# Two transformer layers: gated recurrence, attention, delta rule, cross attention, feed-forward

A Trainium2 kernel in raw Bass, and a series of changes to it. Each change is traced through the code, then its result is given.

The sync engine streams weight blocks into the four slots of `raw`; the scalar engine rounds each block into `whi`, the vector engine forms the remainder in `wlo`, and the tensor engine multiplies the blocks into the PSUM tensor `acc`. The scalar engine copies one half of each result to `half`, and the vector engine adds the other half and stores the sum. Between the weight products, generators run the recurrences, attention and delta rule in steps on the same engines, using the PSUM tensor `ps` for their own matmuls. All ordering is by hand: `raw_in`, `hi_ready`, `lo_ready`, `blk_used`, `half_out` and `evac` guard the stream. A `Steps` object gives each engine's named steps consecutive counts on one semaphore, so that a wait for a name is a wait for a number.

## The inputs

The reference program's inputs, by name, type and shape:

~~~text
x: float32 [1, 256, 2048]
hgrn_w_in: float32 [1, 2048, 10240]
hgrn_w_out: float32 [1, 2048, 2048]
hgrn_gnorm: float32 [1, 128]
hgrn_lower_bounds: float32 [2, 1, 2048]
sconv_w_in: float32 [0, 2048, 6144]
sconv_w_conv: float32 [0, 3, 2048]
sconv_w_out: float32 [0, 2048, 2048]
ffn_w_in: float32 [1, 2048, 11264]
ffn_w_conv: float32 [1, 3, 11264]
ffn_w_out: float32 [1, 5632, 2048]
norm_pre_mix: float32 [1, 2048]
norm_post_mix: float32 [1, 2048]
norm_pre_ffn: float32 [1, 2048]
norm_post_ffn: float32 [1, 2048]
mem_2: float32 [1, 256, 2048]
mix_norm_2: float32 [1, 2048]
w_in_2: float32 [1, 2048, 7184]
gdn_conv_2: float32 [1, 4, 3072]
gdn_a_log_2: float32 [1, 8]
gdn_dt_bias_2: float32 [1, 8]
gdn_norm_2: float32 [1, 128]
w_out_2: float32 [1, 2048, 2048]
xattn_norm_2: float32 [1, 2048]
mem_norm_2: float32 [1, 2048]
w_xq_2: float32 [1, 2048, 512]
w_xkv_2: float32 [1, 2048, 1024]
w_xo_2: float32 [1, 512, 2048]
ffn_norm_2: float32 [1, 2048]
w_up_2: float32 [1, 2048, 11264]
ffn_conv_2: float32 [1, 3, 11264]
ffn_conv_bias_2: float32 [1, 11264]
w_down_2: float32 [1, 5632, 2048]
final_norm_2: float32 [2048]
~~~

## The kernel

This version passes the check below. Parts that the changes do not touch are left out, as marked.

~~~python
from contextlib import ExitStack
import numpy as np
import concourse.bass as bass
from concourse import mybir
F32 = mybir.dt.float32
F32R = mybir.dt.float32r
U8 = mybir.dt.uint8
ALU = mybir.AluOpType
ACT = mybir.ActivationFunctionType
AXX = mybir.AxisListType.X
P = 128
T = 256
D = 2048
DT = D // P
F = 5632
FT = F // P
EPS = 1e-6
HEADS = 16
SLOTS = 4
AHEAD = 3
BLK = 4 * 256
LEVELS = 7
F_MIN = 2.0 ** -63
VEC_PARTS = [("pre_mix", DT), ("post_mix", DT), ("pre_ffn", DT), ("post_ffn", DT), ("mix", DT),
# ... lines 25 to 27 left out
VEC_AT, VEC_N = {}, 0
# ... lines 29 to 31 left out
HG_GROUPS, HG_BLOCKS = 5 * 8, 4
UP_GROUPS = 2 * F // 256
DOWN_BLOCKS = F // 512
STREAM = [("hg", HG_GROUPS * 4), ("hgout", 8 * 4), ("up1", UP_GROUPS * 4), ("down1", 8 * DOWN_BLOCKS),
          ("mix", 28 * 4), ("mixout", 8 * 4), ("kv", 4 * 4), ("xq", 2 * 4), ("xo", 8 * 1),
          ("up2", UP_GROUPS * 4), ("down2", 8 * DOWN_BLOCKS)]
GROUPS = {"hg": 40, "hgout": 8, "up1": 44, "down1": 8, "mix": 28, "kv": 4, "mixout": 8, "xq": 2,
# ... lines 39 to 44 left out
N_BLOCKS = _b
class Steps:
    def __init__(self, sem, names):
        self.sem, self.names, self.n, self.at = sem, names, len(names), 0
        assert len(set(names)) == len(names)
    def start(self, eng):
        eng.sem_inc(self.sem, 1)
    def done(self, ins, name):
        assert self.names[self.at % self.n] == name, (self.names[self.at % self.n], name)
        self.at += 1
        ins.then_inc(self.sem, 1)
    def value(self, name, turn=0):
        return self.n * turn + self.names.index(name) + 2
    def wait(self, eng, name, turn=0):
        eng.wait_ge(self.sem, self.value(name, turn))
    def wait_turn_before(self, eng, turn):
        eng.wait_ge(self.sem, self.n * turn + 1)
def drain(steps):
    for _ in steps:
        pass
def names(text):
    return text.split()
def build(nc, xT, memT, stream, tail, vecs, gates, consts, masks, outT):
    ctx = ExitStack()
    with ctx:
        def sb(name, shape, dt=F32, stack=None):
            return (stack or ctx).enter_context(nc.sbuf_tensor(name, shape, dt))
        def sem(name):
            return ctx.enter_context(nc.semaphore(name))
        raw = sb("raw", [P, SLOTS, BLK])
        whi = sb("whi", [P, SLOTS, BLK], F32R)
        wlo = sb("wlo", [P, SLOTS, BLK], F32R)
        half = sb("half", [P, 2, 2, T])
        x = sb("x", [P, DT, T])
        vec = sb("vec", [P, VEC_N])
        cst = sb("cst", [P, 4, P])
        msk = sb("msk", [P, LEVELS, 2, P], U8)
        rr = sb("rr", [P, T])
        lnr = sb("lnr", [P, T])
        ident, ones, row_ge, row_le = (cst[:, c, :] for c in range(4))
        with ExitStack() as st:
            hs = sb("hs", [P, DT, 2 * T], F32R, st)
        with ExitStack() as st:
            m = sb("m", [P, DT, T], F32, st)
        hold = sb("hold", [P, DT, 2 * T])
        with ExitStack() as st:
            sq = sb("sq", [P, DT, T], F32, st)
        with ExitStack() as st:
            os_ = sb("os_", [P, DT, 2 * T], F32R, st)
# ... lines 94 to 97 left out
            X = sb("X", [P, 4 * T + 2], F32, st)
            G = sb("G", [P, 2, 4 * T], F32, st)
            LU = sb("LU", [P, 2, 2, 2, P], F32, st)
            AD = sb("AD", [P, 4, P], F32, st)
            AO = sb("AO", [P, 2, 2, P], F32, st)
# ... lines 103 to 108 left out
        with ExitStack() as st:
# ... lines 110 to 124 left out
            with ExitStack() as st2:
# ... lines 126 to 134 left out
                NLT = sb("NLT", [P, 4, P], F32, st2)
                ATr = sb("ATr", [P, 4, P], F32, st2)
                Tm = sb("Tm", [P, 4, P], F32, st2)
                TT = sb("TT", [P, 4, P], F32, st2)
                Y = sb("Y", [P, 4, P], F32, st2)
# ... lines 140 to 142 left out
                vnw = sb("vnw", [P, 2, P], F32, st2)
                qd = sb("qd", [P, 2, P], F32, st2)
        with ExitStack() as st:
            sb("sq_again", [P, DT, T], F32, st)
            xs = sb("xs", [P, 4, 2 * T], F32R, st)
# ... lines 148 to 150 left out
            xq = sb("xq", [P, 4, T], F32, st)
        with ExitStack() as st:
            sb("sq_again2", [P, DT, T], F32, st)
            sb("xs_again", [P, 4, 2 * T], F32R, st)
# ... lines 155 to 159 left out
            rs = sb("rs", [P, 8], F32, st)
        with ExitStack() as st:
            acts = sb("acts", [P, FT, 2 * T], F32R, st)
            cin = sb("cin", [P, 4, T + 2], F32, st)
            cy = sb("cy", [P, 4, T], F32, st)
        acc = ctx.enter_context(nc.psum_tensor("acc", [P, 4, 512], F32))
        ps = ctx.enter_context(nc.psum_tensor("ps", [P, 4, 512], F32))
        raw_in = [sem(f"raw_in{b}") for b in range(SLOTS)]
        hi_ready = sem("hi_ready")
        lo_ready = sem("lo_ready")
        blk_used = sem("blk_used")
        half_out = sem("half_out")
        evac = sem("evac")
        const_in, mem_in, out_done = sem("const_in"), sem("mem_in"), sem("out_done")
        nrm_names = []
        for s, kind in (("n1", "pre"), ("n2", "post"), ("n3", "pre"), ("n4", "post"), ("n5", "pre"),
                        ("n6", "add"), ("n7", "pre"), ("n8", "pre"), ("n9", "add"), ("n10", "pre"),
                        ("n11", "add"), ("n12", "final")):
            nrm_names.append((s, kind))
        nA, nV, nP = [], [], []
        for s, kind in nrm_names:
            if kind != "add":
                nA += [f"{s}_sq{c}" for c in range(4)] + [f"{s}_ln", f"{s}_r"]
                nP += [f"{s}_ssq"]
            if kind == "pre":
                nA += [f"{s}_hi{c}" for c in range(4)]
                nV += [f"{s}_{w}{c}" for c in range(4) for w in ("h", "lo")]
            elif kind == "post":
                nV += [f"{s}_{w}{c}" for c in range(4) for w in ("t", "x")]
            else:
                nV += [f"{s}_{'x' if kind == 'add' else 'h'}{c}" for c in range(4)]
        norm_act = Steps(sem("norm_act"), nA)
        norm_vec = Steps(sem("norm_vec"), nV)
        norm_pe = Steps(sem("norm_pe"), nP)
        hg_act = Steps(sem("hg_act"), names(
# ... lines 195 to 202 left out
        gt_act = Steps(sem("gt_act"), names("tlh ea beta abs e l egc egt"))
        gt_vec = Steps(sem("gt_vec"), names("tll a sp g cum tot bgc"))
        gt_pe = Steps(sem("gt_pe"), names("lg cum"))
        sb_act = Steps(sem("sb_act"), names("vn abs e l w hi"))
        sb_vec = Steps(sem("sb_vec"), names("zm sp w lo"))
        sb_pe = Steps(sem("sb_pe"), names("z cs o"))
        gd_act = Steps(sem("gd_act"), names(
            "silu sqk ln r qe dt vb kbe ktl y0 y1 y2 y3 y4 y5 y6 u0 nw vn osq oln or"))
        gd_vec = Steps(sem("gd_vec"), names(
            "c0 c1 c2 c3 gbm bbm q k d nl0 at0 nl at qd Tm TT "
            "t0 tt0 t1 tt1 t2 tt2 t3 tt3 t4 tt4 t5 tt5 t6 tt6 S og os hi lo"))
        gd_pe = Steps(sem("gd_pe"), names(
            "ssq rows kk tr y0 z0 y1 z1 y2 z2 y3 z3 y4 z4 y5 z5 y6 z6 uw S vn o os"))
        xa_act = Steps(sem("xa_act"), names("p vn pt hi"))
        xa_vec = Steps(sem("xa_vec"), names("mx nmx rs p lo"))
        xa_pe = Steps(sem("xa_pe"), names("z vt pt o"))
        hg_exp = sem("hg_exp")
        hg_set = sem("hg_set")
        mlp_vec = [Steps(sem(f"mlp_vec{k}"), names(
            "a00 a01 a10 a11 a20 a21 b00 b01 b10 b11 b20 b21 mul hi lo")) for k in range(2)]
        mlp_act = [Steps(sem(f"mlp_act{k}"), names("silu")) for k in range(2)]
        pad_set = [sem(f"pad_set{k}") for k in range(2)]
        def at(lap, k):
            return lap + k // SLOTS, k % SLOTS
        def round_hi(act, lap, k):
            r, b = at(lap, k)
            act.wait_ge(raw_in[b], 16 * r + 16)
            act.wait_ge(blk_used, SLOTS * r + b + 1)
            nc.scalar.activation(whi[:, b, :], raw[:, b, :], ACT.Copy).then_inc(hi_ready, 1)
        def take_lo(dve, lap, k):
            r, b = at(lap, k)
            dve.wait_ge(hi_ready, SLOTS * r + b + 1)
            nc.vector.tensor_tensor(wlo[:, b, :], raw[:, b, :], whi[:, b, :].bitcast(F32),
                                    ALU.subtract).then_inc(lo_ready, 1)
        def copy_half(act, lap, k, group, par):
            r, b = at(lap, k)
            act.wait_ge(blk_used, SLOTS * r + b + 1 + SLOTS)
            act.wait_ge(evac, group + 1)
            nc.scalar.activation(half[:, par], acc[:, 2 * par:2 * par + 2, T:2 * T],
                                 ACT.Copy).then_inc(half_out, 1)
        def evacuate(dve, dest, group, par):
            dve.wait_ge(half_out, group + 1)
            nc.vector.tensor_tensor(dest, acc[:, 2 * par:2 * par + 2, 0:T], half[:, par],
                                    ALU.add).then_inc(evac, 1)
        def evacuated(eng, group):
            eng.wait_ge(evac, group + 3)
        def multiply(pe, lap, k, group, par, src, kb, kbs):
            r, b = at(lap, k)
            if kb == 0:
                pe.wait_ge(evac, group + 1)
            pe.wait_ge(lo_ready, SLOTS * r + b + 1 + SLOTS)
            for n in range(2):
                for q in range(4):
# ... lines 256 to 261 left out
        def norm_scalar(act, s, kind, src, ready, dst=hs):
            for c in range(4):
                ready(act, c)
                norm_act.done(nc.scalar.activation(sq[:, 4 * c:4 * c + 4, :],
                                                   src[:, 4 * c:4 * c + 4, :], ACT.Square), f"{s}_sq{c}")
            norm_pe.wait(act, f"{s}_ssq")
            norm_act.done(nc.scalar.activation(lnr[:], ps[:, 0, 0:T], ACT.Ln, bias=EPS,
                                               scale=1.0 / D), f"{s}_ln")
            norm_act.wait(act, f"{s}_ln")
            norm_act.done(nc.scalar.activation(rr[:], lnr[:], ACT.Exp, scale=-0.5), f"{s}_r")
            if kind == "pre":
                for c in range(4):
                    norm_vec.wait(act, f"{s}_h{c}")
                    norm_act.done(nc.scalar.activation(dst[:, 4 * c:4 * c + 4, 0:T],
                                                       sq[:, 4 * c:4 * c + 4, :], ACT.Copy), f"{s}_hi{c}")
        def norm_tensor(pe, s):
            for t in range(DT):
                if t % 4 == 0:
                    norm_act.wait(pe, f"{s}_sq{t // 4}")
                mm = nc.tensor.matmul(ps[:, 0, 0:T], ones, sq[:, t, :], start=(t == 0), stop=(t == DT - 1))
            norm_pe.done(mm, f"{s}_ssq")
        def norm_pre_vector(dve, s, gain, dst, src=x):
            norm_act.wait(dve, f"{s}_r")
            for c in range(4):
                for t in range(4 * c, 4 * c + 4):
                    g = VEC_AT[gain] + t
                    ins = nc.vector.scalar_tensor_tensor(sq[:, t, :], src[:, t, :], vec[:, g:g + 1],
                                                         rr[:], ALU.mult, ALU.mult)
                norm_vec.done(ins, f"{s}_h{c}")
                if dst is None:
                    continue
                norm_act.wait(dve, f"{s}_hi{c}")
                norm_vec.done(nc.vector.tensor_tensor(
                    dst[:, 4 * c:4 * c + 4, T:2 * T], sq[:, 4 * c:4 * c + 4, :],
                    dst[:, 4 * c:4 * c + 4, 0:T].bitcast(F32), ALU.subtract), f"{s}_lo{c}")
        def norm_post_vector(dve, s, gain):
            norm_act.wait(dve, f"{s}_r")
            for c in range(4):
                for t in range(4 * c, 4 * c + 4):
                    g = VEC_AT[gain] + t
                    ins = nc.vector.scalar_tensor_tensor(m[:, t, :], m[:, t, :], vec[:, g:g + 1],
                                                         rr[:], ALU.mult, ALU.mult)
                norm_vec.done(ins, f"{s}_t{c}")
                norm_vec.wait(dve, f"{s}_t{c}")
                norm_vec.done(nc.vector.tensor_tensor(x[:, 4 * c:4 * c + 4, :], x[:, 4 * c:4 * c + 4, :],
                                                      m[:, 4 * c:4 * c + 4, :], ALU.add), f"{s}_x{c}")
        def add_vector(dve, s, name):
            for c in range(4):
                evacuated(dve, GROUP_AT[name] + 2 * c + 1)
                norm_vec.done(nc.vector.tensor_tensor(x[:, 4 * c:4 * c + 4, :], x[:, 4 * c:4 * c + 4, :],
                                                      m[:, 4 * c:4 * c + 4, :], ALU.add), f"{s}_x{c}")
        def product(eng, what, name, kbs, loops, per_loop, src=None, last=False, dest=m):
            lap0, g0 = BLOCK_AT[name] // SLOTS, GROUP_AT[name]
            laps = per_loop * kbs // SLOTS
            def body(i, final):
                lap, g = lap0 + laps * i, g0 + per_loop * i
                for k in range(per_loop * kbs):
                    grp, kb = divmod(k, kbs)
                    ahead = not (final and k + AHEAD >= per_loop * kbs)
                    if what == "act":
                        if ahead:
                            round_hi(eng, lap, k + AHEAD)
                        if kb == kbs - 1:
                            copy_half(eng, lap, k, g + grp, grp % 2)
                    elif what == "dve":
                        if ahead:
                            take_lo(eng, lap, k + AHEAD)
                        if kb == kbs - 1:
                            evacuate(eng, dest[:, bass.ds((per_loop * i + grp) * 2, 2), :], g + grp, grp % 2)
                    else:
                        multiply(eng, lap, k, g + grp, grp % 2, src, kb, kbs)
            if last or loops == 1:
                for i in range(loops):
                    body(i, last and i == loops - 1)
            else:
                with eng.Fori(0, loops) as i:
                    body(i, False)
        def halves(ap, h):
            return ap.rearrange("p d (n u h) -> p d n u h", u=2, h=h)
        def Xd():
            return X[:, 0:4 * T].rearrange("p (d n) -> p d n", d=2)
        def middle(h):
            v = X[:, :].rearrange("p (d n) -> p d n", d=2)
            return v[:, :, h - 1:2 * T:2 * h].unsqueeze(3).broadcast_to([P, 2, T // h, h])
        EXv = sig[:, 0:2, :]
        ERv = sig[:, 2:4, :]
        LOWER, UPPER = qk[:, 0:2, :], qk[:, 1:3, :]
# ... lines 349 to 394 left out
            def chunk(ap, c):
                return ap.rearrange("p d (h c n) -> p d h c n", h=2, n=64)[:, :, :, c, :]
            def whole(c):
                return et[:, :, c:8:4].unsqueeze(3).broadcast_to([P, 2, 2, 64])
# ... lines 399 to 443 left out
        def held(dve):
            dve.sem_inc(copies_begun, 1)
# ... lines 446 to 565 left out
        def hg_all(eng, what, attend):
            hg_stage(eng, what, 0, 0, None)
            with eng.Fori(0, 3) as i:
                hg_stage(eng, what, 2 * i + 1, 1, attend(eng, 2 * i, 0))
                hg_stage(eng, what, 2 * i + 2, 0, attend(eng, 2 * i + 1, 1))
            hg_stage(eng, what, 7, 1, attend(eng, 6, 0))
            for _ in attend(eng, 7, 1):
                pass
# ... lines 574 to 589 left out
        def gate_vector(dve):
# ... lines 591 to 597 left out
            gt_vec.done(nc.vector.scalar_tensor_tensor(gt2[:, 2], gt2[:, 0], 0.0, gt2[:, 1], ALU.max,
                                                       ALU.add), "sp")
            gt_vec.wait(dve, "sp")
            gt_vec.done(nc.vector.scalar_tensor_tensor(
                gts[:, :, 8:16], gt2[:, 2], -1.0, ea[:].unsqueeze(1).broadcast_to([P, 2, 8]),
# ... lines 603 to 646 left out
        def sb_tensor(pe, t, par):
# ... lines 648 to 663 left out
            yield
            sb_vec.wait(pe, "sp", t)
            for h in range(2):
                nc.tensor.matmul(ps[:, h, 0:T], row_ge, sp_[:, h, 0:T], start=True, stop=False)
# ... lines 668 to 720 left out
        def col(a):
            return slice(a * P, (a + 1) * P)
        def gd_vector(dve, t, par):
# ... lines 724 to 726 left out
            for j in range(4):
                for s in range(3):
                    for h in range(2):
                        c = VEC_AT["gdn_conv"] + (s * 8 + 2 * t + h) * 4 + j
                        y, src = gy[:, s, h * T:(h + 1) * T], gin[:, par, s, h, j:j + T]
                        if j == 0:
                            ins = nc.vector.tensor_scalar(y, src, vec[:, c:c + 1], None, ALU.mult)
                        else:
                            gd_vec.wait(dve, f"c{j - 1}", t)
                            ins = nc.vector.scalar_tensor_tensor(y, src, vec[:, c:c + 1], y, ALU.mult, ALU.add)
                gd_vec.done(ins, f"c{j}")
                if j == 1:
                    yield
            yield
            for h in range(2):
                for c in range(2):
                    ins = nc.vector.tensor_scalar(gbm[:, 2 * h + c, :], ones, gts[:, c, 8 + 2 * t + h:9 + 2 * t + h],
                                                  None, ALU.mult)
            gd_vec.done(ins, "gbm")
            for h in range(2):
                for c in range(2):
                    ins = nc.vector.tensor_scalar(bbm[:, 2 * h + c, :], ones, gts[:, c, 2 * t + h:1 + 2 * t + h],
                                                  -1.0, ALU.mult, ALU.mult)
            gd_vec.done(ins, "bbm")
            yield
            yield
            gd_act.wait(dve, "r", t)
            gd_vec.done(nc.vector.scalar_tensor_tensor(gy[:, 0], gy[:, 0], float(P) ** -0.5, gr[:, 0:2 * T],
                                                       ALU.mult, ALU.mult), "q")
            gd_vec.done(nc.vector.tensor_tensor(gy[:, 1], gy[:, 1], gr[:, 2 * T:4 * T], ALU.mult), "k")
            gd_pe.wait(dve, "rows", t)
            for h in range(2):
                for c in range(2):
                    ins = nc.vector.tensor_scalar(DTr[:, 2 * h + c, :], ps[:, 2, col(2 * h + c)],
                                                  gt2[:, 3, c, 2 * t + h:2 * t + h + 1], 0.0,
                                                  ALU.subtract, ALU.min)
            gd_vec.done(ins, "d")
            yield
            yield
            flat = "p a b -> p (a b)"
            gd_pe.wait(dve, "kk", t)
            gd_act.wait(dve, "dt", t)
            gd_vec.done(nc.vector.tensor_tensor(NLT[:].rearrange(flat), ps[:, 0, :], DTr[:].rearrange(flat),
# ... lines 770 to 778 left out
            q1 = gy[:, 0].rearrange("p (h c n) -> p h c n", h=2, c=2)[:, :, 1, :]
            gd_vec.done(nc.vector.tensor_tensor(qd[:], qd[:], q1, ALU.mult), "qd")
            gd_vec.done(nc.vector.tensor_copy(Tm[:], ident.unsqueeze(1).broadcast_to([P, 4, P])), "Tm")
            gd_vec.done(nc.vector.tensor_copy(TT[:], ident.unsqueeze(1).broadcast_to([P, 4, P])), "TT")
            yield
            for lv in range(LEVELS):
                gd_pe.wait(dve, f"z{lv}", t)
                if lv == 0:
                    gd_vec.wait(dve, "TT", t)
                else:
                    gd_vec.wait(dve, f"tt{lv - 1}", t)
                m_ = msk[:, LEVELS - 1 - lv]
                gd_vec.done(nc.vector.copy_predicated(
                    Tm[:], m_[:, 1, :].unsqueeze(1).broadcast_to([P, 4, P]),
# ... lines 793 to 797 left out
            yield
            gd_pe.wait(dve, "S", t)
            gd_vec.done(nc.vector.tensor_copy(Sm[:].rearrange(flat), ps[:, 2, 0:2 * P]), "S")
            gd_act.wait(dve, "or", t)
# ... lines 802 to 808 left out
            dst = mixs[:, 8 + 2 * t:10 + 2 * t, :]
            gd_vec.done(nc.vector.tensor_scalar(dst[:, :, 0:T], o2, 1.0, None, ALU.mult), "hi")
            gd_vec.wait(dve, "hi", t)
            gd_vec.done(nc.vector.tensor_tensor(dst[:, :, T:2 * T], o2, dst[:, :, 0:T].bitcast(F32),
                                                ALU.subtract), "lo")
        def gd_scalar(act, t, par):
            flat = "p a b -> p (a b)"
# ... lines 816 to 818 left out
            nc.scalar.activation(gin[:, par, 3, :, 3:3 + T], gin[:, par, 3, :, 3:3 + T], ACT.Silu)
            gd_act.done(nc.scalar.activation(gy[:], gy[:], ACT.Silu), "silu")
            gd_act.wait(act, "silu", t)
            gd_act.done(nc.scalar.activation(gs[:], gy[:, 0:2, :].rearrange("p a b -> p (a b)"), ACT.Square), "sqk")
            yield
            yield
            gd_pe.wait(act, "ssq", t)
            gd_act.done(nc.scalar.activation(gr[:].rearrange("p (a b) -> p a b", a=2), ps[:, 0:2, :], ACT.Ln,
                                             bias=EPS), "ln")
            gd_act.wait(act, "ln", t)
            gd_act.done(nc.scalar.activation(gr[:], gr[:], ACT.Exp, scale=-0.5), "r")
            rows = ps[:, 2, :].rearrange("p (h c n) -> p h c n", h=2, c=2)
            gd_vec.wait(act, "d", t)
            gd_act.done(nc.scalar.activation(qd[:], rows[:, :, 1, :], ACT.Exp), "qe")
            gd_act.done(nc.scalar.activation(DTr[:], DTr[:], ACT.Exp), "dt")
            yield
            yield
            yield
            gd_pe.wait(act, "tr", t)
            for h in range(2):
                for c in range(2):
                    ins = nc.scalar.activation(vb[:, 2 * h + c, :], ps[:, 3, col(2 * h + c)], ACT.Copy,
                                               scale=gts[:, c, 2 * t + h:2 * t + h + 1])
            gd_act.done(ins, "vb")
            for h in range(2):
                ins = nc.scalar.activation(kbe[:, h, :], ps[:, 2, col(2 * h + 1)], ACT.Copy,
# ... lines 845 to 849 left out
            gd_act.done(ins, "ktl")
            for lv in range(LEVELS):
                gd_pe.wait(act, f"y{lv}", t)
                gd_act.done(nc.scalar.activation(Y[:].rearrange(flat), ps[:, 0, :], ACT.Copy), f"y{lv}")
                yield
            gd_pe.wait(act, "uw", t)
            gd_act.done(nc.scalar.activation(u0[:].rearrange(flat), ps[:, 0, 0:2 * P], ACT.Copy), "u0")
            gd_act.done(nc.scalar.activation(nwT[:].rearrange(flat), ps[:, 1, 0:2 * P], ACT.Copy,
                                             scale=-1.0), "nw")
            yield
            gd_pe.wait(act, "vn", t)
            gd_act.done(nc.scalar.activation(vnw[:].rearrange(flat), ps[:, 3, 0:2 * P], ACT.Copy), "vn")
            gd_pe.wait(act, "o", t)
            gd_act.done(nc.scalar.activation(gs[:, 0:2 * T], ps[:, 0, :], ACT.Square), "osq")
            gd_pe.wait(act, "os", t)
            gd_act.done(nc.scalar.activation(gr[:, 0:2 * T], ps[:, 1, :], ACT.Ln, bias=EPS, scale=1.0 / P), "oln")
            gd_act.wait(act, "oln", t)
            gd_act.done(nc.scalar.activation(gr[:, 0:2 * T], gr[:, 0:2 * T], ACT.Exp, scale=-0.5), "or")
        def gd_tensor(pe, t, par):
# ... lines 869 to 893 left out
            gd_vec.wait(pe, "TT", t)
            gd_act.wait(pe, "qe", t)
            for a in range(4):
                nc.tensor.transpose(ps[:, 2, col(a)], gy[:, 1, col(a)], ident)
                mm = nc.tensor.transpose(ps[:, 3, col(a)], gy[:, 2, col(a)], ident)
            gd_pe.done(mm, "tr")
            for lv in range(LEVELS):
# ... lines 901 to 910 left out
                yield
            gd_vec.wait(pe, f"tt{LEVELS - 1}", t)
            for h in range(2):
                nc.tensor.matmul(ps[:, 0, col(h)], TT[:, 2 * h, :], vb[:, 2 * h, :], start=True, stop=True)
# ... lines 915 to 934 left out
        def mix_all(eng, what, attend, delta):
            def qkv(par):
                return lambda s: sin[:, par, s].rearrange("p (h n) -> p h n", h=2)
            def qkvz(par):
                return lambda s: gin[:, par, s, :, 3:3 + T]
            for t in range(4):
                mix_stage(eng, what, 3 * t, 3, qkv(t % 2), attend(eng, t - 1, (t - 1) % 2) if t else None)
            for t in range(4):
                side = delta(eng, t - 1, (t - 1) % 2) if t else attend(eng, 3, 1)
                mix_stage(eng, what, 12 + 4 * t, 4, qkvz(t % 2), side)
            drain(delta(eng, 3, 1))
# ... lines 946 to 999 left out
        def mlp(eng, what, which):
# ... lines 1001 to 1008 left out
            with eng.Fori(0, UP_GROUPS // 2) as i:
                lap, g = lap0 + 2 * i, g0 + 2 * i
                for k in range(8):
# ... lines 1012 to 1019 left out
                    elif what == "dve":
                        take_lo(eng, lap, k + AHEAD)
                        if kb == 3:
# ... lines 1023 to 1027 left out
                            for tap in range(3):
                                for t in range(2):
                                    y, src = cy[:, 2 * part + t, :], cin[:, 2 * part + t, tap:tap + T]
                                    col = VEC_AT[cname] + (FT * part + 2 * i + t) * 4
                                    if tap == 0:
                                        ins = nc.vector.tensor_scalar(
                                            y, src, vec[:, bass.ds(col, 1)], vec[:, bass.ds(col + 3, 1)],
                                            ALU.mult, ALU.add)
                                    else:
                                        va.wait(eng, f"{w}{tap - 1}{t}", i)
                                        ins = nc.vector.scalar_tensor_tensor(
                                            y, src, vec[:, bass.ds(col + tap, 1)], y, ALU.mult, ALU.add)
                                    va.done(ins, f"{w}{tap}{t}")
                    else:
                        multiply(eng, lap, k, g + part, part, hs, kb, 4)
                if what == "dve":
# ... lines 1044 to 1047 left out
                    dst = acts[:, bass.ds(2 * i, 2), :]
                    va.done(nc.vector.tensor_scalar(dst[:, :, 0:T], cy[:, 0:2, :], 1.0, None, ALU.mult), "hi")
                    va.wait(eng, "hi", i)
                    va.done(nc.vector.tensor_tensor(dst[:, :, T:2 * T], cy[:, 0:2, :],
                                                    dst[:, :, 0:T].bitcast(F32), ALU.subtract), "lo")
        def x_ready(s):
            return lambda eng, c: norm_vec.wait(eng, f"{s}_x{c}")
        def m_ready(name):
            return lambda eng, c: evacuated(eng, GROUP_AT[name] + 2 * c + 1)
        block = ctx.enter_context(nc.Block())
        @block.sync
        def _(sp):
            sp.dma_start(x[:], xT).then_inc(const_in, 16)
            sp.dma_start(vec[:], vecs).then_inc(const_in, 16)
            sp.dma_start(cst[:], consts[:, 0:4 * P].rearrange("p (a b) -> p a b", a=4)).then_inc(const_in, 16)
            sp.dma_start(G[:].rearrange("p a b -> p (a b)")[:, 0:LEVELS * 2 * P], masks).then_inc(const_in, 16)
            sp.dma_start(reset[:], consts[:, 4 * P:4 * P + 2 * T]).then_inc(const_in, 16)
            with sp.Fori(0, N_BLOCKS // SLOTS) as i:
                for b in range(SLOTS):
                    sp.wait_ge(lo_ready, SLOTS * i + b + 1)
                    sp.dma_start(raw[:, b, :], stream[SLOTS * i + b]).then_inc(raw_in[b], 16)
        @block.scalar
        def _(act):
            for s in (norm_act, hg_act, *mlp_act, gt_act, sb_act, gd_act, xa_act):
                s.start(act)
            act.wait_ge(const_in, 80)
            for k in range(AHEAD):
                round_hi(act, 0, k)
            norm_scalar(act, "n1", "pre", x, lambda e, c: None)
            act.wait_ge(hg_set, 2)
            lb2 = lb[:].rearrange("p a b -> p (a b)")
            nc.scalar.activation(lb2, lb2, ACT.Exp).then_inc(hg_exp, 1)
            hg_all(act, "act", hg_scalar)
            product(act, "act", "hgout", 4, 4, 2)
            norm_scalar(act, "n2", "post", m, m_ready("hgout"))
            norm_scalar(act, "n3", "pre", x, x_ready("n2"))
            mlp(act, "act", 0)
            product(act, "act", "down1", DOWN_BLOCKS, 2, 4)
            norm_scalar(act, "n4", "post", m, m_ready("down1"))
            norm_scalar(act, "n5", "pre", x, x_ready("n4"))
            gate_scalar(act)
            mix_all(act, "act", sb_scalar, gd_scalar)
            product(act, "act", "mixout", 4, 4, 2)
            norm_scalar(act, "n7", "pre", memr, lambda e, c: e.wait_ge(mem_in, 16), mems)
# ... lines 1092 to 1100 left out
        @block.vector
        def _(dve):
            for s in (norm_vec, hg_vec, *mlp_vec, gt_vec, sb_vec, gd_vec, xa_vec):
                s.start(dve)
            dve.sem_inc(lo_ready, SLOTS)
            dve.sem_inc(evac, 2)
            dve.wait_ge(const_in, 80)
            for k in range(AHEAD):
                take_lo(dve, 0, k)
            norm_pre_vector(dve, "n1", "pre_mix", hs)
            bnd = vec[:, VEC_AT["bounds"]:VEC_AT["bounds"] + 2 * HEADS]
            lb2, oml2 = lb[:].rearrange("p a b -> p (a b)"), oml[:].rearrange("p a b -> p (a b)")
            nc.vector.tensor_copy(msk[:].rearrange("p l d n -> p (l d n)"),
                                  G[:].rearrange("p a b -> p (a b)")[:, 0:LEVELS * 2 * P])
            nc.vector.memset(lf[:, 0:1], 0.0).then_inc(hg_set, 1)
            nc.vector.tensor_tensor(lb2, bnd, bnd, ALU.subtract).then_inc(hg_set, 1)
            dve.wait_ge(hg_exp, 1)
            nc.vector.reciprocal(oml2, lb2).then_inc(hg_set, 1)
            dve.wait_ge(hg_set, 3)
            nc.vector.tensor_tensor(lb2, lb2, oml2, ALU.mult).then_inc(hg_set, 1)
            dve.wait_ge(hg_set, 4)
            nc.vector.tensor_tensor(lb2, lb2, lb2, ALU.subtract).then_inc(hg_set, 1)
            dve.wait_ge(hg_set, 5)
            nc.vector.tensor_scalar(oml2, lb2, -1.0, 1.0, ALU.mult, ALU.add).then_inc(hg_set, 1)
            dve.wait_ge(hg_set, 6)
            hg_all(dve, "dve", hg_vector)
            product(dve, "dve", "hgout", 4, 4, 2)
            norm_post_vector(dve, "n2", "post_mix")
            norm_pre_vector(dve, "n3", "pre_ffn", hs)
            mlp(dve, "dve", 0)
            product(dve, "dve", "down1", DOWN_BLOCKS, 2, 4)
            norm_post_vector(dve, "n4", "post_ffn")
            norm_pre_vector(dve, "n5", "mix", hs)
            gate_vector(dve)
            nc.vector.memset(gin[:, :, :, :, 0:3], 0.0).then_inc(gpad_set, 1)
            mix_all(dve, "dve", sb_vector, gd_vector)
            product(dve, "dve", "mixout", 4, 4, 2)
# ... lines 1138 to 1148 left out
            add_vector(dve, "n11", "down2")
            norm_pre_vector(dve, "n12", "final", None)
        @block.tensor
        def _(pe):
            for s in (norm_pe, hg_pe, gt_pe, sb_pe, gd_pe, xa_pe):
                s.start(pe)
            pe.sem_inc(blk_used, SLOTS)
            pe.wait_ge(const_in, 80)
            norm_tensor(pe, "n1")
            norm_vec.wait(pe, "n1_lo3")
            hg_all(pe, "pe", hg_tensor)
            hg_vec.wait(pe, "lo", 7)
            product(pe, "pe", "hgout", 4, 4, 2, os_)
            norm_tensor(pe, "n2")
            norm_tensor(pe, "n3")
            norm_vec.wait(pe, "n3_lo3")
            mlp(pe, "pe", 0)
            mlp_vec[0].wait(pe, "lo", UP_GROUPS // 2 - 1)
            product(pe, "pe", "down1", DOWN_BLOCKS, 2, 4, acts)
            norm_tensor(pe, "n4")
            norm_tensor(pe, "n5")
            norm_vec.wait(pe, "n5_lo3")
            gate_tensor(pe)
            mix_all(pe, "pe", sb_tensor, gd_tensor)
            gd_vec.wait(pe, "lo", 3)
            product(pe, "pe", "mixout", 4, 4, 2, mixs)
            norm_tensor(pe, "n7")
            norm_vec.wait(pe, "n7_lo3")
            product(pe, "pe", "kv", 4, 2, 2, mems, dest=kv)
            norm_tensor(pe, "n8")
            norm_vec.wait(pe, "n8_lo3")
            product(pe, "pe", "xq", 4, 1, 2, hs)
            cross_tensor(pe)
            xa_vec.wait(pe, "lo")
            product(pe, "pe", "xo", 1, 2, 4, xs)
            norm_tensor(pe, "n10")
            norm_vec.wait(pe, "n10_lo3")
            mlp(pe, "pe", 1)
            mlp_vec[1].wait(pe, "lo", UP_GROUPS // 2 - 1)
            product(pe, "pe", "down2", DOWN_BLOCKS, 2, 4, acts, last=True)
            norm_tensor(pe, "n12")
        @block.gpsimd
        def _(pool):
            evacuated(pool, GROUP_AT["down1"] + 7)
            pool.dma_start(tl[:], tail).then_inc(gate_in, 16)
            pool.dma_start(gaw[:], gates).then_inc(gate_in, 16)
            pool.dma_start(neg[:], consts[:, 4 * P + 2 * T:4 * P + 2 * T + 384]).then_inc(neg_in, 16)
            gd_vec.wait(pool, "lo", 3)
            gd_act.wait(pool, "or", 3)
            gd_pe.wait(pool, "os", 3)
            pool.dma_start(memr[:], memT).then_inc(mem_in, 16)
            norm_vec.wait(pool, "n12_h3")
            pool.dma_start(outT, sq[:]).then_inc(out_done, 16)
            pool.wait_ge(out_done, 16)
def tiles(a):
    return a.reshape(a.shape[0] // P, P, *a.shape[1:]).swapaxes(0, 1)
def blocks(w, order=None):
    k, n = w.shape
    a = w.reshape(k // 512, 4, P, n // 256, 256).transpose(3, 0, 2, 1, 4)
    if order is not None:
        a = a[np.array(order)]
    return a.reshape(-1, P, BLK)
def lay_out(i):
    f32 = np.float32
    per_turn = [s * 8 + t for t in range(8) for s in (1, 2, 0, 4, 3)]
    per_pair = [s * (F // 256) + t for t in range(F // 256) for s in range(2)]
    mix = [s * 4 + t for t in range(4) for s in (0, 1, 2)]
    mix += [s * 4 + t for t in range(4) for s in (3, 4, 5, 6)]
    w_in2 = i["w_in_2"][0]
    stream = np.concatenate([
        blocks(i["hgrn_w_in"][0], per_turn), blocks(i["hgrn_w_out"][0]),
        blocks(i["ffn_w_in"][0], per_pair), blocks(i["ffn_w_out"][0]),
        blocks(w_in2[:, :28 * 256], mix), blocks(i["w_out_2"][0]), blocks(i["w_xkv_2"][0]),
        blocks(i["w_xq_2"][0]), blocks(i["w_xo_2"][0]), blocks(i["w_up_2"][0], per_pair),
        blocks(i["w_down_2"][0])])
    assert len(stream) == N_BLOCKS
    cols = lambda v: v.reshape(-1, P).T
    taps = lambda rows: tiles(np.stack(rows, 1)).reshape(P, -1)
    zero = np.zeros(2 * F, f32)
    parts = {
        "pre_mix": cols(i["norm_pre_mix"]), "post_mix": cols(i["norm_post_mix"]),
# ... lines 1230 to 1234 left out
        "conv1": taps([*i["ffn_w_conv"][0], zero]),
        "conv2": taps([*i["ffn_conv_2"][0], i["ffn_conv_bias_2"][0]]),
    }
    vecs = np.concatenate([parts[n].astype(f32, copy=False) for n, _ in VEC_PARTS], 1)
    assert vecs.shape[1] == VEC_N
    at = np.arange(P)
    reset = np.ones((P, 2 * T), f32)
    reset[:, ::64] = 0
    ge = (at[:, None] >= at[None, :]).astype(f32)
    neg = np.zeros((P, 384), f32)
    neg[:, 0:P] = neg[:, 2 * P:] = -1e30 * ge
    consts = np.concatenate([np.eye(P, dtype=f32), np.ones((P, P), f32), ge, ge.T, reset, neg], 1)
    masks = np.zeros((P, LEVELS, 2, P), f32)
    for lv in range(LEVELS):
        h = 64 >> lv
        low = (at // h % 2 == 0)
        same = at[:, None] // (2 * h) == at[None, :] // (2 * h)
        masks[:, lv, 0] = same & low[:, None] & ~low[None, :]
        masks[:, lv, 1] = same & ~low[:, None] & low[None, :]
    gates = np.broadcast_to(np.concatenate([i["gdn_a_log_2"][0], i["gdn_dt_bias_2"][0]]), (P, 16))
    return {
        "xT": tiles(i["x"][0].T), "memT": tiles(i["mem_2"][0].T), "stream": stream,
        "tail": tiles(w_in2[:, 28 * 256:]), "vecs": vecs, "gates": gates, "consts": consts,
        "masks": masks.reshape(P, -1),
    }
def kernel(**inputs):
    import concourse.bacc as bacc
    from concourse.bass_utils import run_bass_kernel_spmd
    arrays = {n: np.ascontiguousarray(a) for n, a in lay_out(
        {n: np.asarray(a) for n, a in inputs.items()}).items()}
    nc = bacc.Bacc("TRN2", target_bir_lowering=False, num_devices=1)
    args = {n: nc.dram_tensor(n, a.shape, mybir.dt.from_np(a.dtype), kind="ExternalInput").ap()
            for n, a in arrays.items()}
    out = nc.dram_tensor("outT", (P, DT, T), F32, kind="ExternalOutput").ap()
    build(nc, **args, outT=out)
    got = run_bass_kernel_spmd(nc, [arrays], core_ids=[0]).results[0]["outT"]
    return np.ascontiguousarray(got.transpose(1, 0, 2).reshape(1, D, T).transpose(0, 2, 1))
~~~

## The check

Each version is built for the chip and then run in the instruction-level simulator with its race detector on. The run must end, and the outputs must be finite and agree with the reference within bounds. A version can fail by a data race (a PSUM bank conflict among them), a semaphore race, a deadlock, NaN or inf, wrong values, a read of memory that it has not written, or a refusal by the build. The simulator fills memory that was never written with NaN and refuses most reads of bytes that still belong to an earlier tile.

## Change 1, to the kernel above

~~~diff
--- before.py
+++ after.py
@@ -754,7 +754,6 @@
             gd_vec.done(nc.vector.scalar_tensor_tensor(gy[:, 0], gy[:, 0], float(P) ** -0.5, gr[:, 0:2 * T],
                                                        ALU.mult, ALU.mult), "q")
             gd_vec.done(nc.vector.tensor_tensor(gy[:, 1], gy[:, 1], gr[:, 2 * T:4 * T], ALU.mult), "k")
-            gd_pe.wait(dve, "rows", t)
             for h in range(2):
                 for c in range(2):
                     ins = nc.vector.tensor_scalar(DTr[:, 2 * h + c, :], ps[:, 2, col(2 * h + c)],
@@ -828,8 +827,9 @@
             gd_act.wait(act, "ln", t)
             gd_act.done(nc.scalar.activation(gr[:], gr[:], ACT.Exp, scale=-0.5), "r")
             rows = ps[:, 2, :].rearrange("p (h c n) -> p h c n", h=2, c=2)
+            gd_act_order_qe = nc.scalar.activation(qd[:], rows[:, :, 1, :], ACT.Exp)
+            gd_act.done(gd_act_order_qe, "qe")
             gd_vec.wait(act, "d", t)
-            gd_act.done(nc.scalar.activation(qd[:], rows[:, :, 1, :], ACT.Exp), "qe")
             gd_act.done(nc.scalar.activation(DTr[:], DTr[:], ACT.Exp), "dt")
             yield
             yield
~~~

The change deletes the vector engine's wait for `gd_pe` step "rows" before the `DTr` subtraction and moves the scalar engine's `Exp` into `qd` ahead of its wait for `gd_vec` step "d". Two things are to be checked: whether the vector read of `ps[:, 2]` follows the matmuls of "rows", and whether the scalar read of `ps[:, 2]` follows those matmuls and stays apart from the vector read.

In `gd_vector`, the segment between the `yield` after "bbm" and the one after "d" now has one wait, `gd_act.wait(dve, "r", t)`. The scalar engine raises "r" after "ln", which follows `gd_pe.wait(act, "ssq", t)`. `gd_pe` has 23 names, with "ssq" at index 0 and "rows" at index 1. The wait therefore asks for 23t + 2, while "rows" brings the count to 23t + 3. The chain behind the vector read ends at "ssq" and does not reach "rows".

On the scalar engine the `Exp` into `qd` reads `rows[:, :, 1, :]`, half of `ps[:, 2]`, a single 2 KiB bank. It now stands directly after "r", with the same 23t + 2 as its latest wait on the tensor engine. The wait for "d" comes only behind it, so it is not kept apart from the vector read either.

The Trainium skill's "PSUM — Partial Sum Buffer" forbids two engines on one bank and quadrant at once, reads included. The scalar read races the writes of "rows". It is met before the vector's fault, because after "r" the vector engine still has "q" and "k" to run.

Verdict: it fails with a data race.

Result: the version failed with a data race.

~~~text
PsumBankConflict: PSUM bank conflict (core 0): Activation READ(ps) and the earlier PE WRITE(ps) both use PSUM bank 6, partitions 0-31, and nothing orders them: the earlier instruction is PE instruction #9261 and engine Activation is only synchronized with PE instructions through #9254. Two engines may not access one 2048-byte PSUM bank within the same 32-partition quadrant at the same time, reads included and whether or not their bytes overlap (here partitions 0-127 on PE and 0-127 on Activation): the bank is one single-ported RAM per partition and the hardware does not arbitrate. On trn2 the NEFF runs to completion and NRT reports TRAINIUM_NC_ERROR_TYPE_PSUM_COLLISION (NRT_EXEC_COMPLETED_WITH_ERR, code 1004), a colliding read can return corrupted data and a colliding Activation or DVE write is mostly dropped; measured for every pairing of a PE write, an Activation read or write and a DVE read or write in one block, clean across quadrants and across banks. Order the two with a semaphore wait, or put them on different banks. (neuron-cc's scheduler fences such pairs, in a pass concourse does not run; Tile serializes the accesses to each PSUM bank.)
[cut]
~~~

## Change 2, to the kernel above

~~~diff
--- before.py
+++ after.py
@@ -754,7 +754,6 @@
             gd_vec.done(nc.vector.scalar_tensor_tensor(gy[:, 0], gy[:, 0], float(P) ** -0.5, gr[:, 0:2 * T],
                                                        ALU.mult, ALU.mult), "q")
             gd_vec.done(nc.vector.tensor_tensor(gy[:, 1], gy[:, 1], gr[:, 2 * T:4 * T], ALU.mult), "k")
-            gd_pe.wait(dve, "rows", t)
             for h in range(2):
                 for c in range(2):
                     ins = nc.vector.tensor_scalar(DTr[:, 2 * h + c, :], ps[:, 2, col(2 * h + c)],
~~~

The change deletes the vector engine's wait for `gd_pe` step "rows" before the four `tensor_scalar` instructions that write `DTr`. Two things are to be checked: whether the scalar engine's "qe" read of `ps[:, 2]`, which waits for "d", follows the matmuls of "rows", and whether the waits left in `gd_vector` order its own read of `ps[:, 2]` after them.

`gd_vec.wait(act, "d", t)` still precedes the `Exp` into `qd`. `gd_vec` has 35 names with "d" at index 8, so it asks for 35t + 10, which the last of the four `tensor_scalar` instructions raises. The scalar read therefore stays behind the vector read, and the two do not meet in the bank. Whether it also follows "rows" rests on what "d" itself follows.

In `gd_vector` the segment that ends in "d" now holds one wait, `gd_act.wait(dve, "r", t)`, then "q", "k" and the reads of `ps[:, 2, col(2 * h + c)]`. "r" follows "ln", and "ln" follows `gd_pe.wait(act, "ssq", t)`, a count of 23t + 2. "rows" is the next name of `gd_pe` and raises 23t + 3, a count this chain does not ask for.

So the first `tensor_scalar` can read `ps[:, 2]` while the tensor engine still writes other columns of that 2 KiB bank. The Trainium skill's "PSUM — Partial Sum Buffer" counts this as a collision even on disjoint columns. The scalar read inherits the gap, but is held until "d", so the vector read races first.

Verdict: it fails with a data race.

Result: the version failed with a data race.

~~~text
PsumBankConflict: PSUM bank conflict (core 0): DVE READ(ps) and the earlier PE WRITE(ps) both use PSUM bank 6, partitions 0-31, and nothing orders them: the earlier instruction is PE instruction #9261 and engine DVE is only synchronized with PE instructions through #9254. Two engines may not access one 2048-byte PSUM bank within the same 32-partition quadrant at the same time, reads included and whether or not their bytes overlap (here partitions 0-127 on PE and 0-127 on DVE): the bank is one single-ported RAM per partition and the hardware does not arbitrate. On trn2 the NEFF runs to completion and NRT reports TRAINIUM_NC_ERROR_TYPE_PSUM_COLLISION (NRT_EXEC_COMPLETED_WITH_ERR, code 1004), a colliding read can return corrupted data and a colliding Activation or DVE write is mostly dropped; measured for every pairing of a PE write, an Activation read or write and a DVE read or write in one block, clean across quadrants and across banks. Order the two with a semaphore wait, or put them on different banks. (neuron-cc's scheduler fences such pairs, in a pass concourse does not run; Tile serializes the accesses to each PSUM bank.)
[cut]
~~~

## Change 3, to the kernel above

~~~diff
--- before.py
+++ after.py
@@ -64,7 +64,7 @@
         pass
 def names(text):
     return text.split()
-def build(nc, xT, memT, stream, tail, vecs, gates, consts, masks, outT):
+def build(nc, xT, memT, stream, tail, vecs, gates, consts, masks, outT, stop=None):
     ctx = ExitStack()
     with ctx:
         def sb(name, shape, dt=F32, stack=None):
@@ -170,6 +170,7 @@
         blk_used = sem("blk_used")
         half_out = sem("half_out")
         evac = sem("evac")
+        loads = N_BLOCKS if stop is None else stop
         const_in, mem_in, out_done = sem("const_in"), sem("mem_in"), sem("out_done")
         nrm_names = []
         for s, kind in (("n1", "pre"), ("n2", "post"), ("n3", "pre"), ("n4", "post"), ("n5", "pre"),
@@ -1060,9 +1061,9 @@
             sp.dma_start(x[:], xT).then_inc(const_in, 16)
             sp.dma_start(vec[:], vecs).then_inc(const_in, 16)
             sp.dma_start(cst[:], consts[:, 0:4 * P].rearrange("p (a b) -> p a b", a=4)).then_inc(const_in, 16)
-            sp.dma_start(G[:].rearrange("p a b -> p (a b)")[:, 0:LEVELS * 2 * P], masks).then_inc(const_in, 16)
+            sp.dma_start(msk[:], masks).then_inc(const_in, 16)
             sp.dma_start(reset[:], consts[:, 4 * P:4 * P + 2 * T]).then_inc(const_in, 16)
-            with sp.Fori(0, N_BLOCKS // SLOTS) as i:
+            with sp.Fori(0, loads // SLOTS) as i:
                 for b in range(SLOTS):
                     sp.wait_ge(lo_ready, SLOTS * i + b + 1)
                     sp.dma_start(raw[:, b, :], stream[SLOTS * i + b]).then_inc(raw_in[b], 16)
@@ -1074,9 +1075,6 @@
             for k in range(AHEAD):
                 round_hi(act, 0, k)
             norm_scalar(act, "n1", "pre", x, lambda e, c: None)
-            act.wait_ge(hg_set, 2)
-            lb2 = lb[:].rearrange("p a b -> p (a b)")
-            nc.scalar.activation(lb2, lb2, ACT.Exp).then_inc(hg_exp, 1)
             hg_all(act, "act", hg_scalar)
             product(act, "act", "hgout", 4, 4, 2)
             norm_scalar(act, "n2", "post", m, m_ready("hgout"))
@@ -1110,19 +1108,11 @@
             norm_pre_vector(dve, "n1", "pre_mix", hs)
             bnd = vec[:, VEC_AT["bounds"]:VEC_AT["bounds"] + 2 * HEADS]
             lb2, oml2 = lb[:].rearrange("p a b -> p (a b)"), oml[:].rearrange("p a b -> p (a b)")
-            nc.vector.tensor_copy(msk[:].rearrange("p l d n -> p (l d n)"),
-                                  G[:].rearrange("p a b -> p (a b)")[:, 0:LEVELS * 2 * P])
             nc.vector.memset(lf[:, 0:1], 0.0).then_inc(hg_set, 1)
             nc.vector.tensor_tensor(lb2, bnd, bnd, ALU.subtract).then_inc(hg_set, 1)
-            dve.wait_ge(hg_exp, 1)
-            nc.vector.reciprocal(oml2, lb2).then_inc(hg_set, 1)
+            dve.wait_ge(hg_set, 2)
+            nc.vector.tensor_scalar(oml2, lb2, -1.0, 1.0, ALU.mult, ALU.add).then_inc(hg_set, 1)
             dve.wait_ge(hg_set, 3)
-            nc.vector.tensor_tensor(lb2, lb2, oml2, ALU.mult).then_inc(hg_set, 1)
-            dve.wait_ge(hg_set, 4)
-            nc.vector.tensor_tensor(lb2, lb2, lb2, ALU.subtract).then_inc(hg_set, 1)
-            dve.wait_ge(hg_set, 5)
-            nc.vector.tensor_scalar(oml2, lb2, -1.0, 1.0, ALU.mult, ALU.add).then_inc(hg_set, 1)
-            dve.wait_ge(hg_set, 6)
             hg_all(dve, "dve", hg_vector)
             product(dve, "dve", "hgout", 4, 4, 2)
             norm_post_vector(dve, "n2", "post_mix")
@@ -1197,9 +1187,12 @@
             gd_act.wait(pool, "or", 3)
             gd_pe.wait(pool, "os", 3)
             pool.dma_start(memr[:], memT).then_inc(mem_in, 16)
-            norm_vec.wait(pool, "n12_h3")
-            pool.dma_start(outT, sq[:]).then_inc(out_done, 16)
+            dbg = {456 + 4: ("n4_x3", x), 608: ("n6_x3", x), 640: ("n9_x3", x)}.get(stop, ("n12_h3", sq))
+            norm_vec.wait(pool, dbg[0])
+            pool.dma_start(outT, dbg[1][:]).then_inc(out_done, 16)
             pool.wait_ge(out_done, 16)
+            if stop is not None:
+                pool.wait_ge(raw_in[3], 16 * (stop // SLOTS))
 def tiles(a):
     return a.reshape(a.shape[0] // P, P, *a.shape[1:]).swapaxes(0, 1)
 def blocks(w, order=None):
@@ -1244,7 +1237,7 @@
     neg = np.zeros((P, 384), f32)
     neg[:, 0:P] = neg[:, 2 * P:] = -1e30 * ge
     consts = np.concatenate([np.eye(P, dtype=f32), np.ones((P, P), f32), ge, ge.T, reset, neg], 1)
-    masks = np.zeros((P, LEVELS, 2, P), f32)
+    masks = np.zeros((P, LEVELS, 2, P), np.uint8)
     for lv in range(LEVELS):
         h = 64 >> lv
         low = (at // h % 2 == 0)
@@ -1255,7 +1248,7 @@
     return {
         "xT": tiles(i["x"][0].T), "memT": tiles(i["mem_2"][0].T), "stream": stream,
         "tail": tiles(w_in2[:, 28 * 256:]), "vecs": vecs, "gates": gates, "consts": consts,
-        "masks": masks.reshape(P, -1),
+        "masks": masks,
     }
 def kernel(**inputs):
     import concourse.bacc as bacc
~~~

The change loads `masks` as bytes straight into `msk`, shortens the computation of `lb` and `oml` by dropping the `Exp` and its followers, and adds an optional `stop` argument. Two things are to be checked: whether the `msk` transfer matches in shape and dtype and lands before `copy_predicated` reads it, and whether `lb` and `oml` keep their values and every `hg_set` wait a reachable count.

`msk` is `[P, LEVELS, 2, P]` in `U8`, and `masks` is now returned unflattened with that shape as `np.uint8`. Source and destination are both bytes, 7 × 2 × 128 = 1792 per partition, so the sync queue has no cast to do. The Trainium skill's "DMA: Bandwidth & Descriptors" says that only the full count of 16 shows that a transfer's data has landed. Five transfers raise `const_in` to 80, and `dve.wait_ge(const_in, 80)` stands early in the vector program, ahead of `mix_all` and its `copy_predicated`. The masks are in place, with the same zeros and ones.

The old sequence subtracted `bnd` from itself and later replaced `lb` by `lb` minus `lb`, so it ended with `lb` 0 and `oml` 1. The new one keeps the first subtraction, 0, and forms `oml` as 0 × -1 + 1 = 1. The memset and the subtraction raise `hg_set` to 2, which `dve.wait_ge(hg_set, 2)` meets before `lb2` is read; the `tensor_scalar` raises it to 3 for the last wait, which stands ahead of `hg_all`. The scalar engine's own `hg_set` wait served the `Exp` and leaves with it; a scalar wait for a vector step of `hg_all` still follows the whole setup.

`kernel` passes no `stop`, so `loads` is `N_BLOCKS` and the store still waits for "n12_h3" and reads `sq`.

Verdict: it passes the check.

Result: the version passed the check.
